# A change to a kernel

A Trainium2 kernel in raw Bass. Each change is traced through the code before it is run; then its result is given, and at the end why.

## The inputs

From the reference program:

~~~python
D_MODEL = 2048
BATCH = 1
SEQ = 256
DEPTH = 1
HEAD_DIM = 128
N_ATTN_HEADS = 8
ATTN_WIDTH = N_ATTN_HEADS * HEAD_DIM
CONV_CHANNELS = D_MODEL - ATTN_WIDTH
CONV_GROUPS = 8
MIX_WIDTH = ATTN_WIDTH + CONV_CHANNELS
IN_COLS = 3 * ATTN_WIDTH + 2 * CONV_CHANNELS
MOBA_BLOCK = 256
MOBA_TOPK = 3
Q_CHUNK = 64
CONV_WIDTH = 31
D_FF = 4 * D_MODEL
RMS_EPS = 1e-6
LN_EPS = 1e-5
DEPTH_2 = 2
GRID_W = 64
CTX_LEN = 256
HALF_DIM = HEAD_DIM // 2
AXIS_FREQS = HEAD_DIM // 4
ROPE_THETA = 10000.0
N_HEADS_A = 8
N_KV_A = 2
N_HEADS_B = 8
N_KV_B = 2
G_A = N_HEADS_A // N_KV_A
G_B = N_HEADS_B // N_KV_B
Q_BLOCK = 128
WINDOW = 128
BAND = Q_BLOCK + 2 * WINDOW
ATTN_SCALE = HEAD_DIM ** -0.5
NEG_INF = -1e30
Q_W = (N_HEADS_A + N_HEADS_B) * HEAD_DIM
KV_A_W = N_KV_A * HEAD_DIM
KV_B_W = N_KV_B * HEAD_DIM
KV_W = 2 * KV_A_W + 2 * KV_B_W
ATTN_WIDTH_2 = Q_W
EVEN_IN = Q_W + KV_W + ATTN_WIDTH_2
POOL_WIDTH = D_MODEL
POOL_SIZES = (2, 4, 8, 16)
N_POOL_GROUPS = len(POOL_SIZES)
EPS = 1e-6
def setup_inputs(seed=0):
    out = dict(first_inputs(seed))
    for name, value in second_inputs(seed + 1).items():
        if name != "x":
            out[name + "_2"] = value
    return out
def setup_inputs(seed=0):
    import zlib
    import numpy as np
    out = dict(_drawn_inputs(seed))
    spreads = {}
    factors = {'g_mix_pre': 2.945,
     'b_glu': 3.598,
     'ln_conv_g': 3.406,
     'ln_conv_b': 4.214,
     'g_mix_post': 3.649,
     'g_ffn_pre': 4.186,
     'g_ffn_post': 4.714,
     'ev_mod_b_2': 3.235,
     'ev_pre_g_2': 5.105,
     'ev_post_g_2': 22.478,
     'ev_q_norm_2': 8.0,
     'ev_k_norm_2': 8.0,
     'ev_sink_2': 8.0,
     'od_mod_b_2': 4.494,
     'od_pre_g_2': 4.745,
     'od_post_g_2': 23.053,
     'od_pool_scale_2': 3.255}
    for name, (base, spread) in spreads.items():
        noise = np.random.default_rng([zlib.crc32(name.encode()), seed]).standard_normal(out[name].shape)
        drawn = base * np.exp(spread * noise) if base else spread * noise
        out[name] = __import__('jax').numpy.asarray(drawn.astype(out[name].dtype))
    for name, factor in factors.items():
        out[name] = (out[name] * factor).astype(out[name].dtype)
    return out
~~~

## The kernel

This version passes the check below. Parts that the changes do not touch are left out, as marked.

~~~python
import math
from contextlib import ExitStack
import numpy as np
import concourse.bass as bass
import concourse.mybir as mybir
F32 = mybir.dt.float32
F32R = mybir.dt.float32r
ACT = mybir.ActivationFunctionType
ALU = mybir.AluOpType
AX = mybir.AxisListType
P = 128
T = 256
TT = T // P
D = 2048
KT = D // P
# ... lines 16 to 18 left out
KPS = KT // STEPS
SLOTS = 4
FT = BW // P
HEADS = 8
HD = 128
CONV_TILES = 8
TAPS = 31
# ... lines 26 to 38 left out
BLOCK, ACC = {}, {}
_b = _a = 0
for _name, _nb, _na in PRODUCTS:
    BLOCK[_name], ACC[_name] = _b, _a
# ... lines 43 to 55 left out
MOD_VECTORS = dict(MOD_UNITS)
# ... lines 57 to 76 left out
R0, R1, R2, R3, SCRATCH = 0, 4096, 8192, 10240, 11264
HPAD = T + PAD
UPAD = T + 2 * POOL_PAD
def build_program(nc, io, out):
# ... lines 81 to 85 left out
    with ExitStack() as ctx:
        def sb(name, shape, dt=F32):
            return ctx.enter_context(nc.sbuf_tensor(name, shape, dt))
        def sem(name):
            return ctx.enter_context(nc.semaphore(name))
# ... lines 91 to 94 left out
        mod_sum = sb("mod_sum", [P, 2, D])
        a_pair = sb("a_pair", [P, 2, KT, T], F32R)
        a_hi, a_lo = a_pair[:, 0], a_pair[:, 1]
        b_hi = sb("b_hi", [P, KT, T], F32R)
        b_lo = sb("b_lo", [P, KT, T], F32R)
# ... lines 100 to 122 left out
        banks = ctx.enter_context(nc.psum_tensor("banks", [P, 8, 512], F32))
        aux = banks[:, 4:8, :]
        two_banks = [banks[:, 2 * i:2 * i + 2, :].rearrange("p a n -> p (a n)") for i in range(4)]
        acc = two_banks[:2]
        wide_acc = [banks[:, 0:4, :], aux]
# ... lines 128 to 133 left out
        def view(off, *shape):
            n = math.prod(shape)
            v = scratch[:, off:off + n]
            if len(shape) == 2:
                v = v.rearrange("p (a b) -> p a b", a=shape[0])
            elif len(shape) == 3:
                v = v.rearrange("p (a b c) -> p a b c", a=shape[0], b=shape[1])
            return v
        Y = view(R0, TT, D)
        X = view(R1, TT, D)
        grow = view(R2, D)
        xy_junk = view(R3 + 512, 512).bitcast(mybir.dt.bfloat16).rearrange("p (t n) -> p t n", t=TT)
        junk = view(R3, 512).bitcast(mybir.dt.bfloat16).rearrange("p (t n) -> p t n", t=TT)
        qk_T = view(R0, 2 * HEADS, T)
        conv_in = view(R1, CONV_TILES, HPAD)
        v_tok1 = view(R1 + CONV_TILES * HPAD, TT, HEADS * HD)
        o = R1 + CONV_TILES * HPAD + TT * HEADS * HD
        sig = view(o, FT, T)
        prob1 = view(o, 2, 3 * P)
        rstd_b = ln_rstd[:].unsqueeze(1).to_broadcast([P, FT, T])
        token_diag = ln_rstd[:].rearrange("p (t n) -> p t n", t=TT)
        score1 = [aux[:, i, P:4 * P] for i in range(2)]
        seen = [slice(0, P), slice(P, 3 * P)]
        prob_T1 = view(o + 4 * T, 3 * P)
        out_acc = [acc[0][:, :], acc[1][:, :], aux[:, 0:2, :].rearrange("p a n -> p (a n)"), acc[1][:, :]]
        ln_mean = aux[:, 2, 0:T]
        ln_var = aux[:, 3, 0:T]
        head_o = table[:, 512:1024].rearrange("p (b t) -> p b t", b=2)
        conv_y = mod_sum[:, 1, :].rearrange("p (c t) -> p c t", c=CONV_TILES)
        conv_sq = view(R1, CONV_TILES, T)
        last_gained = mod_sum[:, 1, 0:BW]
        def y_part(before, tt, c):
            return last_gained if before == 0 and (tt, c) == (TT - 1, NBLK - 1) else Y[:, tt, span(BW * c, BW)]
        ff_sum = Y
# ... lines 168 to 174 stand in the diff
        ctx_cols = view(R0, KT, T)
        ctx_row = aux[:, 2, 0:T]
        ctx_junk = mod_sum[:, 1, :].bitcast(mybir.dt.bfloat16).rearrange("p (t n) -> p t n", t=TT)
        rope_t = [mod_sum[:, 1, 1024 * i:1024 * (i + 1)] for i in range(2)]
        rope_t_late = [mod_sum[:, 1, 1024 + 512 * i:1024 + 512 * (i + 1)] for i in range(2)]
        aux_high = aux[:, 2:4, :].rearrange("p a n -> p (a n)")
        kv_acc = [(acc[0][:, :], aux_high), (acc[1][:, :], acc[0][:, :])]
# ... lines 182 to 188 stand in the diff
        gated = view(R2, FT, T)
        mod_tmp = view(R2 + 2048, 4, T)
        silu_g = view(R0, KT, T)
        u_low = view(R0 + 1024, FT, T)
        u_pad = view(R2, FT, UPAD)
        win_a = view(R2 + FT * UPAD, FT, UPAD)
        win_b = mod_sum[:, 1, 0:FT * UPAD].rearrange("p (c t) -> p c t", c=FT)
        pooled = view(R0, FT, T)
        def col(name, i, n=1):
            c = COL[name]
            return cols[:, bass.ds(c + i, n)] if not isinstance(i, int) else cols[:, c + i:c + i + n]
# ... lines 200 to 210 left out
        mod_acc = sem("mod_acc")
# ... lines 212 to 250 left out
        ln_act = sem("ln_act")
        conv_hi = sem("conv_hi")
        conv_ready = sem("conv_ready")
        heads_hi = sem("heads_hi")
# ... lines 255 to 260 stand in the diff
        neg_max = sem("neg_max")
        exp_done = sem("exp_done")
        sum_ready = sem("sum_ready")
        inv_ready = sem("inv_ready")
# ... lines 265 to 267 left out
        pv_done = sem("pv_done")
# ... lines 269 to 286 left out
        q_T_ready = sem("q_T_ready")
# ... lines 288 to 300 left out
        def span(i, n):
            return slice(i, i + n) if isinstance(i, int) else bass.ds(i, n)
        def norm_bank(m, k):
            j = k // 2
            return aux[:, 2 + j % 2 if m == 3 else 3 if k == 1 else j % 4, T * (k % 2):T * (k % 2) + T]
        block = ctx.enter_context(nc.Block())
        HEAD1, HEAD2 = 0, HEADS
        @block.sync
        def _(sp):
# ... lines 310 to 316 left out
            def rows(first=0):
                return lambda k: slice(first + k, first + k + 4)
# ... lines 319 to 381 left out
            with sp.Fori(0, 4) as i:
# ... lines 383 to 392 left out
            with sp.Fori(2, 4) as i:
                load_block(BLOCK["evo"] + i, W, rows(), bass.ds(BW * i, BW))
            W = weights["od_w_in"]
            with sp.Fori(0, 8) as i:
# ... lines 397 to 404 left out
            with sp.Fori(2, 4) as i:
# ... lines 406 to 412 left out
        def _(pool):
            nc.gpsimd.memset(ones[:], 1.0).then_inc(ones_ready, 1)
            def load_half(unit, layer, part, kt, half):
                pool.wait_ge(mod_acc, MOD_STEP0[unit] + MOD_VECTORS[unit] * (2 * kt + half - 1))
                nc.gpsimd.dma_start(mod_raw[:, half, :],
                                    mod_w[layer][:, span(kt, 1), part * D + half * MH:part * D + (half + 1) * MH]
                                    ).then_inc(mod_in[half], 16)
# ... lines 420 to 428 left out
            def load_mod(unit, layer, part, first, last):
                if last == first + 1:
                    for half in range(2):
                        load_half(unit, layer, part, first, half)
                else:
                    with pool.Fori(first, last) as kt:
                        for half in range(2):
                            load_half(unit, layer, part, kt, half)
            pool.wait_ge(split_done, 8 + 4)
            first_loads("ev_gate", "ev", 2)
            load_mod("ev_gate", "ev", 2, 1, KT)
            first_loads("ev_shift", "ev", 0)
            load_mod("ev_shift", "ev", 0, 1, KT)
            first_loads("ev_scale", "ev", 1)
# ... lines 443 to 466 stand in the diff
        def _(act):
            def split_hi(b, steps):
                for s in steps:
                    act.wait_ge(step_done, 8 * b + s + 1)
                    if s % 2 == 0 and (s or not isinstance(b, int) or b):
                        act.wait_ge(raw_in[s // 2], 16 * (b + 1))
                    nc.scalar.activation(w_hi[:, s % SLOTS], raw[:, s // 2, KPS * (s % 2):KPS * (s % 2) + KPS, :],
                                         ACT.Copy).then_inc(hi_ready, 1)
# ... lines 475 to 486 left out
            def sums_of_squares(src, product, tiles=range(TT)):
                for tt in tiles:
                    nc.scalar.activation(product[:, tt, :], src[:, tt, :], ACT.Square, accum_out=norm_s[:, tt:tt + 1]).then_inc(ssq_ready, 1)
# ... lines 490 to 502 left out
            def norm_scaled(m, scale, hi, pairs):
                for j in pairs:
                    act.wait_ge(tr_done, KT // 2 * m + j + 1)
                    for k in (2 * j, 2 * j + 1):
                        nc.scalar.activation(hi[:, k, :], norm_bank(m, k), ACT.Copy, scale=scale[:, k:k + 1]).then_inc(norm_hi, 1)
            def first_column(m, scale, shift, hi):
# ... lines 509 to 514 left out
                nc.scalar.activation(hi[:, 1, :], mod_tmp[:, 1, :], ACT.Copy).then_inc(pair_tmp, 1)
            def pair_modulated(m, scale, shift, hi, pairs):
                for j in pairs:
# ... lines 518 to 526 left out
                    if j % 2 == 0:
                        act.wait_ge(norm_tmp, NORM_TMP0[m] + j)
                        nc.scalar.activation(hi[:, 2 * j:2 * j + 2, :], mod_tmp[:, 2 * j % 4:2 * j % 4 + 2, :], ACT.Copy).then_inc(norm_hi, 2)
# ... lines 530 to 533 left out
            def ctx_pair(j):
# ... lines 535 to 540 left out
                nc.scalar.activation(b_hi[:, 2 * j:2 * j + 2, :], mod_tmp[:, 2 * j % 4:2 * j % 4 + 2, :], ACT.Copy).then_inc(norm_hi, 2)
            def row_block(name, i, par, tiles=range(TT), tiles_done=0):
                act.wait_ge(acc_free, 2 + ACC[name] + i)
                for tt in tiles:
# ... lines 545 to 548 left out
                    nc.scalar.activation(junk[:, tt, :], acc[par][:, BW * tt:BW * (tt + 1)], ACT.Square,
                                         accum_out=ssq_part[:, tt, span(i, 1)]).then_inc(y_squared, 1)
# ... lines 551 to 576 left out
            for i in range(2):
# ... lines 578 to 583 left out
                nc.scalar.activation(sig, wide_low[0], ACT.Copy).then_inc(u_low_out, 1)
# ... lines 585 to 608 left out
            def ahead1(steps):
                for f in steps:
# ... lines 611 to 616 left out
                    nc.scalar.activation(w_hi[:, f % SLOTS], raw[:, unit % 4, KPS * half:KPS * half + KPS, :],
                                         ACT.Copy).then_inc(hi_ready, 1)
            def head_read1(h):
                act.wait_ge(pv_done, h + 3)
                if h >= 2:
                    act.wait_ge(heads_ready, h - 1)
                nc.scalar.activation(head_o[:, h % 2, :], aux[:, 3, 0:T], ACT.Copy).then_inc(head_copied, 1)
                act.wait_ge(head_copied, h + 1)
                nc.scalar.activation(b_hi[:, h, :], head_o[:, h % 2, :], ACT.Copy).then_inc(heads_hi, 1)
            def head_slot1(m):
                p = m % 2
                if m >= 1:
                    act.wait_ge(prob_tr, m)
                    nc.scalar.activation(prob_T1, aux[:, 2, 0:3 * P], ACT.Copy).then_inc(prob_T_ready, 1)
# ... lines 631 to 663 left out
            for k in range(CONV_TILES + 1):
# ... lines 665 to 667 left out
                if k:
                    act.wait_ge(conv_sq_ready, 2 + k)
                    nc.scalar.activation(b_hi[:, HEADS + k - 1, :], conv_sq[:, k - 1, :], ACT.Copy).then_inc(conv_hi, 1)
# ... lines 671 to 703 left out
            nc.scalar.activation(ln_rstd[:], aux[:, 0, 0:T], ACT.Copy).then_inc(rstd_ready, 1)
            def ff_hidden(g):
                for bi in range(4):
# ... lines 707 to 714 left out
                    nc.scalar.activation(hid, wide_low[bi % 2], ACT.Copy).then_inc(low_out, 1)
# ... lines 716 to 718 left out
                    nc.scalar.activation(b_hi[:, 4 * bi:4 * bi + FT, :], relu, ACT.Square).then_inc(hid_hi, 1)
# ... lines 720 to 769 left out
            def q_block(b, par, n):
                block_done(b)
                nc.scalar.activation(q_sb[n % 2], acc[par][:, :], ACT.Copy).then_inc(acc_free, 1)
            def head_squares(src, m):
                act.wait_ge(acc_free, 2 + ACC["evq"] + (m + 1 if m < 2 else 6))
                if m:
                    act.wait_ge(q_roped, 1 if m == 1 else 4)
                nc.scalar.activation(rope_t[0], src, ACT.Square).then_inc(q_sq, 1)
            def head_root(m):
                act.wait_ge(head_var, m + 1)
# ... lines 780 to 789 stand in the diff
                sums_of_squares(Y, ctx_junk, [tt])
            split_hi(b + 1, range(2))
            root("ctx")
            load_ctx_cols(0)
# ... lines 794 to 815 left out
            q_block(BLOCK["evq"] + 3, 1, 3)
            q_out(2)
            for m in range(2):
                b = BLOCK["evkv"] + m
# ... lines 820 to 825 stand in the diff
                kv = (kB_sb if m else q_sb[0]).rearrange("p (t n) -> p t n", t=4)
                for side in (range(2) if m == 0 else (1, 0)):
                    if m == 1 and side == 0:
                        split_hi(b + 1, [3])
                    a4 = kv_acc[m][side].rearrange("p (t n) -> p t n", t=TT)
                    nc.scalar.activation(kv[:, 2 * side:2 * side + 2, :], a4[:, :, 0:256], ACT.Copy)
                    nc.scalar.activation(v_tok2[:, 2 * side:2 * side + 2, 256 * m:256 * (m + 1)], a4[:, :, 256:512],
                                         ACT.Copy).then_inc(acc_free, 1)
# ... lines 834 to 837 left out
            def prob_copy(h, half, bank=2):
                act.wait_ge(prob_tr, HEADS + 2 * h + half + 1)
                nc.scalar.activation(prob_T2[:, 2 * half:2 * half + 2, :], aux[:, bank, :].rearrange("p (k t) -> p k t", t=T),
                                     ACT.Copy).then_inc(prob_T_ready, 1)
            def head_read(h):
                act.wait_ge(pv_done, HEAD2 + h + 3)
                nc.scalar.activation(q_T[:, span(h, 1), :], aux[:, 3, 0:T].rearrange("p (a t) -> p a t", a=1),
                                     ACT.Copy).then_inc(head_out, 1)
            def z_silu(i):
                block_done(Z + i)
                if not isinstance(i, int) or i > 0:
                    act.wait_ge(z_mul, i)
                nc.scalar.activation(z_gate, acc[0][:, :].rearrange("p (f t) -> p f t", f=FT), ACT.Silu).then_inc(acc_free, 1)
# ... lines 851 to 857 stand in the diff
                    ahead = Z + i + (j >= 2), (2 * j + 4) % STEPS
                    if j == 0 and not first:
                        z_silu(i - 1)
                    if not first or j >= 2:
                        head_read(h - 2)
                    if not first or j >= 1:
                        prob_copy(h - 1, 0)
                    act.wait_ge(neg_max, HEAD2 + h + 1)
                    for tt in range(TT):
                        e = nc.scalar.activation(prob2[:, p, tt, :], score2[p][:, 512 * tt:512 * (tt + 1)], ACT.Exp,
                                                 bias=soft[:, p, 2 + tt:3 + tt], scale=SCALE,
                                                 accum_out=soft[:, p, 4 + tt:5 + tt])
# ... lines 870 to 887 stand in the diff
            z_silu(3)
            split_hi(BLOCK["evo"], [4])
            head_read(15)
# ... lines 891 to 893 left out
            for n in range(4):
# ... lines 895 to 898 left out
                elif n < 3:
# ... lines 900 to 923 left out
            def u_round(g):
                act.wait_ge(u_pooled, g + 1)
                nc.scalar.activation(b_hi[:, FT * g:FT * (g + 1), :], pooled, ACT.Copy).then_inc(u_hi, 1)
            act.wait_ge(u_zero, 1)
            for g in range(4):
# ... lines 929 to 938 left out
                nc.scalar.activation(u_low, wide_low[g % 2], ACT.Copy).then_inc(low_out, 1)
# ... lines 940 to 943 left out
            for n in range(4):
# ... lines 945 to 955 left out
                nc.scalar.activation(silu_g[:, FT * n:FT * (n + 1), :], wide_low[n % 2], ACT.Copy).then_inc(low_out, 1)
            b = BLOCK["pool"]
            for g in range(4):
# ... lines 959 to 962 left out
                nc.scalar.activation(a_hi[:, FT * g:FT * (g + 1), :], gated, ACT.Copy).then_inc(p_hi, 1)
# ... lines 964 to 980 left out
        def _(dve):
# ... lines 982 to 986 left out
            def split_lo(b, steps):
                for s in steps:
                    dve.wait_ge(hi_ready, 8 * b + s + 1)
                    nc.vector.tensor_tensor(w_lo[:, s % SLOTS], raw[:, s // 2, KPS * (s % 2):KPS * (s % 2) + KPS, :],
                                            w_hi[:, s % SLOTS].bitcast(F32), ALU.subtract).then_inc(split_done, 1)
# ... lines 992 to 997 left out
            def each_ahead(b, between, last=8, first=0):
                for i in range(last):
                    if i >= first:
                        split_lo(b + (i >= 4), ((4 + i) % STEPS,))
                    between(i)
# ... lines 1003 to 1009 left out
            def mod_step(unit, kt, half):
                vectors = MOD_VECTORS[unit]
                dve.wait_ge(mod_in[half], 16 * (MOD_LOAD0[unit] // 2 + kt + 1))
                for v in range(vectors):
                    n = MOD_STEP0[unit] + vectors * (2 * kt + half) + v
                    c = silu_c[:, v, span(kt, 1)]
                    s = mod_sum[:, v, MH * half:MH * (half + 1)]
                    if isinstance(kt, int) and kt == 0:
                        nc.vector.tensor_scalar(s, mod_raw[:, half, :], c, None, ALU.mult).then_inc(mod_acc, 1)
                    else:
                        dve.wait_ge(mod_acc, n + 1 - 2 * vectors)
                        nc.vector.scalar_tensor_tensor(s, mod_raw[:, half, :], c, s, ALU.mult, ALU.add).then_inc(mod_acc, 1)
            def halves(unit, h0, n):
                for h in range(h0, h0 + n):
                    mod_step(unit, h // 2, h % 2)
# ... lines 1025 to 1028 left out
            def turn_parts(unit, v, part, sums_before, temp, first, count):
                n = TURN_END[unit] - 4 * (MOD_VECTORS[unit] - v)
                for i in range(first, first + count):
                    half = i // 2
                    if i == 0:
                        dve.wait_ge(mod_acc, MOD_END[unit])
                        if sums_before:
                            dve.wait_ge(mod_summed, sums_before)
                    if n + i:
                        dve.wait_ge(mod_turned, n + i)
                    if i % 2 == 0:
                        nc.vector.transpose(temp[half], mod_sum[:, v, MH * half:MH * (half + 1)]).then_inc(mod_turned, 1)
                    else:
                        nc.vector.tensor_reduce(mod_part[:, part, MH // 32 * half:MH // 32 * (half + 1)],
                                                temp[half].rearrange("p (b j) -> p b j", j=32), AX.X, ALU.add).then_inc(mod_turned, 1)
            raw_temp = [mod_raw[:, half, :] for half in range(2)]
# ... lines 1045 to 1061 left out
            def norm_scaled(m, scale, hi, lo, pairs):
                for j in pairs:
                    for k in (2 * j, 2 * j + 1):
                        dve.wait_ge(norm_hi, KT * m + (k + 1 if j == 0 else 2 * j + 2))
                        nc.vector.scalar_tensor_tensor(lo[:, k, :], norm_bank(m, k), scale[:, k:k + 1],
                                                       hi[:, k, :].bitcast(F32), ALU.mult, ALU.subtract).then_inc(a_ready, 1)
            def pair_modulated(m, scale, shift, hi, lo, pairs):
                for j in pairs:
# ... lines 1070 to 1079 left out
                    nc.vector.tensor_tensor(lo[:, 2 * j:2 * j + 2, :], tmp, hi[:, 2 * j:2 * j + 2, :].bitcast(F32),
                                            ALU.subtract).then_inc(a_ready, 2)
            def first_pair(m, scale, shift, hi, lo):
# ... lines 1083 to 1086 left out
                for k in range(2):
                    if k == 1:
                        dve.wait_ge(pair_tmp, m)
                    nc.vector.tensor_tensor(lo[:, k, :], mod_tmp[:, k, :], hi[:, k, :].bitcast(F32), ALU.subtract).then_inc(a_ready, 1)
# ... lines 1091 to 1120 left out
            def ctx_low(j):
                dve.wait_ge(norm_hi, KT * 3 + 2 * j + 2)
                nc.vector.tensor_tensor(b_lo[:, 2 * j:2 * j + 2, :], mod_tmp[:, 2 * j % 4:2 * j % 4 + 2, :],
                                        b_hi[:, 2 * j:2 * j + 2, :].bitcast(F32), ALU.subtract).then_inc(a_ready, 2)
# ... lines 1125 to 1153 left out
            def conv_taps(n):
                for o in range(tap_now[0], min(tap_now[0] + n, CONV_TILES * TAPS)):
                    pair, t, c = o // (2 * TAPS), o % (2 * TAPS) // 2, o % 2
                    ct = 2 * pair + c
                    src, y, w = conv_in[:, ct, t:t + T], conv_y[:, ct, :], col("w_dw", TAPS * ct + t)
# ... lines 1159 to 1190 left out
            def ahead1(f):
# ... lines 1192 to 1196 left out
                nc.vector.tensor_tensor(w_lo[:, f % SLOTS], raw[:, unit % 4, KPS * half:KPS * half + KPS, :],
                                        w_hi[:, f % SLOTS].bitcast(F32), ALU.subtract).then_inc(split_done, 1)
            def softmax1(m):
                p = m % 2
                s = score1[p]
                dve.wait_ge(scores, m + 1)
# ... lines 1203 to 1209 left out
            def head_low1(h):
                dve.wait_ge(heads_hi, h + 1)
                nc.vector.tensor_tensor(b_lo[:, h, :], head_o[:, h % 2, :], b_hi[:, h, :].bitcast(F32),
                                        ALU.subtract).then_inc(heads_ready, 1)
# ... lines 1214 to 1242 left out
            nc.vector.tensor_tensor(conv_y, conv_y, ln_rstd[:].unsqueeze(1).to_broadcast([P, CONV_TILES, T]),
                                    ALU.subtract).then_inc(ln_centre, 1)
# ... lines 1245 to 1258 left out
            for k in range(CONV_TILES):
                dve.wait_ge(conv_hi, k + 1)
                nc.vector.tensor_tensor(b_lo[:, HEADS + k, :], conv_sq[:, k, :], b_hi[:, HEADS + k, :].bitcast(F32),
                                        ALU.subtract).then_inc(conv_ready, 1)
# ... lines 1263 to 1386 left out
            def ff_mods(n):
                def turn(unit, part, sums_before, temp, p, start):
                    first, count = spread(p, start, start + 5 * MOD_VECTORS[unit], 4 * MOD_VECTORS[unit])
                    if count:
                        turn_parts(unit, first // 4, part + first // 4, sums_before, temp, first % 4, count)
                def go(i):
                    p = 8 * n + i
                    if 6 <= p < 28:
                        first, count = spread(p, 6, 28, 11)
# ... lines 1396 to 1420 left out
            def hidden_low(n):
                bi = n % 4
                dve.wait_ge(hid_hi, n + 1)
                nc.vector.tensor_tensor(b_lo[:, FT * bi:FT * (bi + 1), :], hid,
                                        b_hi[:, FT * bi:FT * (bi + 1), :].bitcast(F32), ALU.subtract).then_inc(hid_ready, 1)
# ... lines 1426 to 1508 left out
            def head_norm(m, src, gain):
                dve.wait_ge(q_sq, m + 1)
                link(nc.vector.tensor_reduce(head_s[:, 0:8], rope_t[0].rearrange("p (h d) -> p h d", h=8), AX.X, ALU.add))
                nc.vector.tensor_scalar(head_s[:, 0:8], head_s[:, 0:8], 1.0 / HD, RMS_EPS, ALU.mult, ALU.add).then_inc(head_var, 1)
                dve.wait_ge(head_std, m + 1)
                link(nc.vector.reciprocal(head_s[:, 8:16], head_s[:, 8:16]))
                link(nc.vector.tensor_tensor(src, src, head_s[:, 8:16].unsqueeze(2).to_broadcast([P, 8, HD]), ALU.mult))
                link(nc.vector.tensor_tensor(src, src, qk_gain[:, gain, :].unsqueeze(1).to_broadcast([P, 8, HD]), ALU.mult))
            def rope(src, heads, temps=rope_t, between=None):
                n = TT * heads * HD
                t1 = temps[0][:, 0:n].rearrange("p (t h d) -> p t h d", t=TT, h=heads)
                t2 = temps[1][:, 0:n].rearrange("p (t h d) -> p t h d", t=TT, h=heads)
                half = HD // 2
                cos = rope_cos.unsqueeze(2).to_broadcast([P, TT, heads, HD])
                sin = rope_sin.unsqueeze(2).to_broadcast([P, TT, heads, HD])
                nc.vector.tensor_tensor(t1, src, cos, ALU.mult)
                nc.vector.tensor_tensor(t2[:, :, :, 0:half], src[:, :, :, half:HD], sin[:, :, :, 0:half], ALU.mult)
                if between:
                    between()
                link(nc.vector.tensor_tensor(t2[:, :, :, half:HD], src[:, :, :, 0:half], sin[:, :, :, half:HD], ALU.mult))
                nc.vector.tensor_tensor(src, t1, t2, ALU.add).then_inc(q_roped, 1)
# ... lines 1530 to 1535 left out
            for n in range(3):
# ... lines 1537 to 1557 left out
                if n:
                    ctx_low(pairs[2])
                if n == 2:
                    halves("od_shift", 16, 1)
# ... lines 1562 to 1576 stand in the diff
                rope(kB_sb[:, 0:512].rearrange("p (t h d) -> p t h d", t=TT, h=2), 2, rope_t_late)
            Z = BLOCK["evz"]
            def z_gating(i):
                dve.wait_ge(head_out, 2 + 4 * (i + 1))
                dve.wait_ge(acc_free, 2 + ACC["evz"] + i + 1)
                heads = q_T[:, span(4 * i, FT), :]
                nc.vector.tensor_tensor(heads, heads, z_gate, ALU.mult).then_inc(z_mul, 1)
            def z_split(i):
                dve.wait_ge(z_hi, i + 1)
                nc.vector.tensor_tensor(b_lo[:, span(4 * i, FT), :], q_T[:, span(4 * i, FT), :],
                                        b_hi[:, span(4 * i, FT), :].bitcast(F32), ALU.subtract).then_inc(z_ready, 1)
            def head_slots(i, windowed, first=False):
                for j in range(4):
                    h = 4 * i + j
                    p = j % 2
                    ahead = Z + i + (j >= 2), (2 * j + 4) % STEPS
                    s3 = score2[p].rearrange("p (t k) -> p t k", t=TT)
                    dve.wait_ge(scores, HEAD2 + h + 1)
                    if windowed:
                        nc.vector.tensor_tensor(s3[:, :, 0:T], s3[:, :, 0:T], band, ALU.add).then_inc(biased, 1)
                        dve.wait_ge(biased, h + 1)
                    nc.vector.tensor_reduce(soft[:, p, 0:2], s3, AX.X, ALU.max).then_inc(head_max, 1)
                    dve.wait_ge(head_max, HEAD2 + h + 1)
                    if windowed:
                        nc.vector.tensor_scalar(soft[:, p, 2:4], soft[:, p, 0:2], -SCALE, neg_sink[:, span(h - 8, 1)],
                                                ALU.mult, ALU.min).then_inc(neg_max, 1)
                    else:
                        nc.vector.tensor_scalar(soft[:, p, 2:4], soft[:, p, 0:2], -SCALE, None, ALU.mult).then_inc(neg_max, 1)
                    if j == 1 and not first:
                        z_gating(i - 1)
                    if first and j == 0:
                        late_rope()
                    dve.wait_ge(exp_done, HEAD2 + h + 1)
                    if windowed:
                        nc.vector.tensor_tensor(soft[:, p, 4:6], soft[:, p, 4:6], soft[:, p, 6:8], ALU.add).then_inc(sum_ready, 1)
                        dve.wait_ge(sum_ready, h - 7)
                    nc.vector.reciprocal(soft[:, p, 0:2], soft[:, p, 4:6]).then_inc(inv_ready, 1)
                    dve.wait_ge(inv_ready, HEAD2 + h + 1)
# ... lines 1615 to 1629 stand in the diff
            split_lo(BLOCK["evo"], [5])
            z_split(3)
            def evo_beside(n):
                gate = each("od_gate", 4 * (n - 1), (1, 1, 0) if n == 3 else (1, 1, 1, 1)) if n else None
                def go(m):
                    if n == 0:
                        turn_parts("od_scale", 0, 1, 3, raw_temp, m, 1)
# ... lines 1637 to 1647 left out
            for n in range(4):
# ... lines 1649 to 1654 left out
                if n < NBLK - 1:
                    gained(2 * (NBLK + n), n, acc[(n + 1) % 2], gained_tile)
                    dve.wait_ge(gained_tile, TT * (NBLK + n + 1))
                    dve.sem_inc(acc_free, 1)
            def last_tile(tt):
                gained(2 * (2 * NBLK - 1), NBLK - 1, acc[0], gained_tile, [tt])
# ... lines 1661 to 1679 left out
            def pool_windows(g):
                size = POOL_SIZES[g]
                bufs = (win_a, win_b)
                def add(level):
                    w, out_of = 2 ** (level + 1), 8 - 2 ** level
                    lo, hi = POOL_PAD - out_of, POOL_PAD + T + out_of
                    src = bufs[(level + 1) % 2] if level else u_pad
                    if level == 0:
                        e = nc.vector.tensor_tensor(bufs[0][:, :, lo:hi], src[:, :, lo - 1:hi - 1], src[:, :, lo:hi], ALU.add)
                    else:
                        e = nc.vector.tensor_tensor(bufs[level % 2][:, :, lo:hi], src[:, :, lo - w // 4:hi - w // 4],
                                                    src[:, :, lo + w // 4:hi + w // 4], ALU.add)
                    link(e)
                def part(m):
# ... lines 1694 to 1702 left out
                    if m == 2:
                        mean = bufs[(levels - 1) % 2][:, :, POOL_PAD:POOL_PAD + T]
                        link(nc.vector.tensor_tensor(mean, mean, inv_cnt[:, g, :].unsqueeze(1).to_broadcast([P, FT, T]), ALU.mult))
                        nc.vector.tensor_tensor(pooled, mean, u_pad[:, :, POOL_PAD:POOL_PAD + T], ALU.subtract).then_inc(u_pooled, 1)
                    if m == 3:
                        dve.wait_ge(u_hi, g + 1)
                        nc.vector.tensor_tensor(b_lo[:, FT * g:FT * (g + 1), :], pooled, b_hi[:, FT * g:FT * (g + 1), :].bitcast(F32),
                                                ALU.subtract).then_inc(u_ready, 1)
# ... lines 1711 to 1733 left out
            for g in range(4):
# ... lines 1735 to 1750 left out
                nc.vector.tensor_tensor(a_lo[:, FT * g:FT * (g + 1), :], gated, a_hi[:, FT * g:FT * (g + 1), :].bitcast(F32),
                                        ALU.subtract).then_inc(p_ready, 1)
# ... lines 1753 to 1773 left out
        def _(pe):
            def step_feature(b, s, a2, hi, lo, first=None, tile_ready=None):
                first = s == 0 if first is None else first
                for t in range(KPS):
# ... lines 1778 to 1780 left out
                    for f in range(FT):
# ... lines 1782 to 1786 left out
                        last = nc.tensor.matmul(o, wl, hi[:, k, :], start=False, stop=t == KPS - 1, skip_group_check=True)
                return last
            def wide_step(b, s, rows, out, tile_ready=None):
# ... lines 1790 to 1799 left out
                if s % 2:
# ... lines 1801 to 1804 left out
                    for t in range(KPS):
                        last = both(t)
                else:
# ... lines 1808 to 1811 left out
                    for t in range(KPS):
                        last = low(t)
# ... lines 1814 to 1821 left out
            def step_tokens(b, s, a2, hi, lo, slot=None, tile_ready=None):
                slot = s % SLOTS if slot is None else slot
                for t in range(KPS):
# ... lines 1825 to 1827 left out
                    for tt in range(TT):
# ... lines 1829 to 1832 left out
                        last = nc.tensor.matmul(o, lo[:, k, P * tt:P * (tt + 1)], w_hi[:, slot, t, :], skip_group_check=True,
# ... lines 1834 to 1892 left out
            def norm_product(m, b, a, form, lead):
# ... lines 1894 to 1896 left out
                for s in range(STEPS):
# ... lines 1898 to 1900 left out
                    (wide_step(b, s, a_pair, wide_acc[0], tile_ready) if form is wide_step
                     else form(b, s, acc[0][:, :], a_hi, a_lo, tile_ready=tile_ready)).then_inc(step_done, 1)
# ... lines 1903 to 1922 left out
            pe.sem_inc(pv_done, 2)
# ... lines 1924 to 1928 left out
            def qkv_step(n, s):
# ... lines 1930 to 1934 left out
                form(b, s, acc[n % 2][:, :], a_hi, a_lo).then_inc(step_done, 1)
            def scores1(m):
# ... lines 1937 to 1942 left out
                e.then_inc(scores, 1)
# ... lines 1944 to 1948 left out
            def out_step(n):
# ... lines 1950 to 1959 left out
                step_tokens(BLOCK["out"], s, out_acc[column], b_hi, b_lo, n % SLOTS).then_inc(step_done, 1)
# ... lines 1961 to 1967 left out
            def weigh_v1(h):
# ... lines 1969 to 1975 left out
                e.then_inc(pv_done, 1)
# ... lines 1977 to 2017 left out
            def ff_outer(g, base, last=False):
                for bi in range(4):
                    product(BLOCK["ff"] + 8 * g + 4 + bi, ACC["ff"] + 8 * g + 4 + bi, outer_acc(FF_GROUPS - 1 if last else 0, bi),
                            step_tokens, b_hi, b_lo, hid_ready, FT, base, by_tile=last and bi == 3)
# ... lines 2022 to 2041 left out
            def q_transposes(n, tiles):
                pe.wait_ge(q_roped, n + 1)
                if n:
                    pe.wait_ge(q_T_ready, n)
                src = q_sb[n % 2] if n < 5 else kB_sb
                for x, (dst, s) in enumerate(tiles):
                    o = acc[1][:, P * dst:P * (dst + 1)] if n == 5 else aux[:, dst // 4, P * (dst % 4):P * (dst % 4 + 1)]
                    e = nc.tensor.transpose(o, src[:, P * s:P * (s + 1)], ident[:])
# ... lines 2050 to 2052 left out
            for n in range(4):
# ... lines 2054 to 2060 left out
                if n:
                    product(BLOCK["evq"] + n, ACC["evq"] + n, acc[n % 2], step_tokens, a_hi, a_lo, beside=ctx_beside)
# ... lines 2063 to 2066 left out
            for m in range(2):
                b = BLOCK["evkv"] + m
                x_acc, ctx_acc = kv_acc[m]
                pe.wait_ge(acc_free, ACC["evkv"] + 1 + m)
                for s in range(STEPS):
                    pe.wait_ge(split_done, 8 * b + s + 9)
                    step_tokens(b, s, x_acc, a_hi, a_lo)
                    if m == 1 and s == 0:
                        pe.wait_ge(acc_free, 2 + ACC["evkv"] + 1)
                    step_tokens(b, s, ctx_acc, b_hi, b_lo).then_inc(step_done, 1)
                    if s == 3:
                        q_transposes(3 + m, q_tiles if m == 0 else k_tiles)
            pe.wait_ge(q_T_ready, 5)
            Z = BLOCK["evz"]
            def prob_transposes(h, j, half, bank=2):
                p = j % 2
                pe.wait_ge(prob_ready, TT * (HEAD2 + h + 1))
                if bank == 2 and (half or not isinstance(h, int) or h > 0):
                    pe.wait_ge(prob_T_ready, HEADS + 2 * h + half)
                for k in range(2):
                    for tt in range(TT):
                        e = nc.tensor.transpose(aux[:, bank, T * k + P * tt:T * k + P * (tt + 1)],
                                                prob2[:, p, tt, P * (2 * half + k):P * (2 * half + k + 1)], ident[:])
                e.then_inc(prob_tr, 1)
            def weigh_v(h, i):
                pe.wait_ge(v_staged, i + 1)
                pe.wait_ge(prob_T_ready, HEADS + 2 * h + 2)
                pe.wait_ge(head_out, 2 + h)
                for k in range(4):
                    e = nc.tensor.matmul(aux[:, 3, 0:T], v_stage2[:, k, :], prob_T2[:, k, :], start=k == 0, stop=k == 3)
                e.then_inc(pv_done, 1)
            def z_step(i, s):
                pe.wait_ge(split_done, 8 * (Z + i) + s + 9)
                step_feature(Z + i, s, acc[0][:, :], a_hi, a_lo).then_inc(step_done, 1)
            def head_slots(i, first=False):
# ... lines 2102 to 2114 stand in the diff
                    if j == 0:
                        pe.wait_ge(acc_free, 1 + ACC["evz"] if first else 2 + ACC["evz"] + i)
                    z_step(i, 2 * j)
                    if first and j == 2:
                        pe.wait_ge(exp_done, HEAD2 + 2)
                        q_transposes(5, k_tiles)
                    if before:
                        prob_transposes(h - 1, j + 1, 1)
                    z_step(i, 2 * j + 1)
# ... lines 2124 to 2130 stand in the diff
                if s == 0:
                    prob_transposes(15, 3, 1, 0)
                if s == 1:
                    weigh_v(15, 3)
            for n in range(4):
                product(BLOCK["evo"] + n, ACC["evo"] + n, acc[(n + 1) % 2], step_tokens, b_hi, b_lo, z_ready, FT, 0,
                        beside=None if n else last_head, by_tile=n == 3)
                if n == 1:
                    sum_mod("od_scale", 2, 3)
# ... lines 2140 to 2143 left out
            with pe.Fori(0, 2) as i:
                for par in range(2):
                    wide_product(BLOCK["odg"] + 2 * i + par, ACC["odg"] + 2 * i + par, par)
            b = BLOCK["pool"]
            for g in range(4):
                pe.wait_ge(acc_free, ACC["pool"] + g + 1)
                pe.wait_ge(u_ready, g + 1)
                for x in range(2):
                    s = 2 * g + x
                    pe.wait_ge(split_done, 8 * b + s + 9)
                    step_feature(b, s, acc[g % 2][:, :], b_hi, b_lo, first=x == 0).then_inc(step_done, 1)
# ... lines 2155 to 2157 left out
            for n in range(4):
                product(BLOCK["odo"] + n, ACC["odo"] + n, acc[n % 2], step_tokens, a_hi, a_lo, p_ready, FT, 0, by_tile=n == 3)
def shape_constants():
# ... lines 2161 to 2164 left out
    freqs = HD // 4
# ... lines 2166 to 2216 left out
~~~

## The check

Each version is built for the chip and then run in the instruction-level simulator with its race detector on. The run must end, and the outputs must be finite and agree with the reference within bounds. A version can fail by a data race, a semaphore race, a deadlock, NaN or inf, wrong values, a read of memory that it has not written, or a refusal by the build. The simulator fills memory that was never written with NaN and refuses most reads of bytes that still belong to an earlier tile.

## Change 1, to the kernel above

~~~diff
--- before.py
+++ after.py
@@ -168,7 +168,8 @@
         relu = view(R2, FT, T)
         hid = view(R2 + FT * T, FT, T)
         q_T = view(R0, 16, T)
-        k_T = view(R1, 4, 512)
+        k_hi = [b_hi[:, 4 * i + 2:4 * i + 4, :] for i in range(4)]
+        k_lo = [b_lo[:, 4 * i + 2:4 * i + 4, :] for i in range(4)]
         v_tok2 = view(R1 + 2048, 4, 512)
         q_sb = [view(R2 + 1024 * i, 1024) for i in range(2)]
         kB_sb = view(R2 + 2048, 1024)
@@ -182,7 +183,6 @@
         CTX_PAIRS = ((0, 1), (2, 3, 4), (5, 6, 7))
         prob2 = mod_sum[:, 1, :].rearrange("p (b t k) -> p b t k", b=2, t=TT)
         prob_T2 = view(R2, 4, T)
-        q_stage2 = view(R2 + 1024, 2, T)
         v_stage2 = view(R2 + 1536, 4, HD)
         z_gate = view(R2 + 2048, FT, T)
         score2 = [aux[:, 0:2, :].rearrange("p a n -> p (a n)"), acc[1][:, :]]
@@ -255,6 +255,8 @@
         heads_ready = sem("heads_ready")
         q_staged = sem("q_staged")
         v_staged = sem("v_staged")
+        q_rounded = sem("q_rounded")
+        k_low = sem("k_low")
         scores = sem("scores")
         biased = sem("biased")
         head_max = sem("head_max")
@@ -443,24 +445,14 @@
             load_mod("ev_scale", "ev", 1, 1, KT)
             first_loads("od_shift", "od", 0)
             load_mod("od_shift", "od", 0, 1, KT)
-            def stage_q(h, par):
-                if not isinstance(h, int) or h >= 2:
-                    pool.wait_ge(scores, HEAD2 + h - 1)
-                nc.gpsimd.tensor_copy(q_stage2[:, par, :], q_T[:, span(h, 1), :].rearrange("p a t -> p (a t)")).then_inc(q_staged, 1)
-            def head_slots(i, slots):
-                for j in slots:
-                    stage_q(4 * i + j + 1, (j + 1) % 2)
-                    if j == 0:
-                        pool.wait_ge(pv_done, HEAD2 + 4 * i + 2)
-                        nc.gpsimd.tensor_copy(v_stage2, v_tok2[:, :, span(i * HD, HD)]).then_inc(v_staged, 1)
-                    for half in range(2):
-                        load_half("od_scale", "od", 1, 4 * i + j + 1, half)
-            pool.wait_ge(q_T_ready, 5)
-            stage_q(0, 0)
             first_loads("od_scale", "od", 1, "od_shift")
-            with pool.Fori(0, 3) as i:
-                head_slots(i, range(4))
-            head_slots(3, range(3))
+            load_mod("od_scale", "od", 1, 1, 5)
+            for h in range(15):
+                if h % 4 == 0:
+                    pool.wait_ge(pv_done, HEAD2 + h + 2)
+                    nc.gpsimd.tensor_copy(v_stage2, v_tok2[:, :, span(h // 4 * HD, HD)]).then_inc(v_staged, 1)
+                for piece in (range(10 + 2 * h, 12 + 2 * h) if h < 8 else range(h + 18, h + 19) if h < 14 else ()):
+                    load_half("od_scale", "od", 1, piece // 2, piece % 2)
             first_loads("od_gate", "od", 2, "od_scale")
             load_mod("od_gate", "od", 2, 1, KT)
         @block.scalar
@@ -780,10 +772,16 @@
                 nc.scalar.activation(head_s[:, 8:16], head_s[:, 0:8], ACT.Sqrt).then_inc(head_std, 1)
             def q_out(n):
                 act.wait_ge(q_tr, n + 1)
-                src = acc[1][:, :].rearrange("p (a n) -> p a n", a=2) if n == 5 else aux[:, 0:2, :]
-                dst = (q_T[:, FT * n:FT * (n + 1), :] if n < 4 else k_T[:, 2 * (n - 4):2 * (n - 4) + 2, :])
-                nc.scalar.activation(dst, src if n >= 4 else src.rearrange("p a (h t) -> p (a h) t", t=T),
-                                     ACT.Copy).then_inc(q_T_ready, 1)
+                if n < 4:
+                    nc.scalar.activation(q_T[:, FT * n:FT * (n + 1), :], aux[:, 0:2, :].rearrange("p a (h t) -> p (a h) t", t=T),
+                                         ACT.Copy).then_inc(q_T_ready, 1)
+                else:
+                    src = acc[1][:, :].rearrange("p (a n) -> p a n", a=2) if n == 5 else aux[:, 0:2, :]
+                    for a in range(2):
+                        e = nc.scalar.activation(k_hi[2 * n - 8 + a], src[:, a, :].rearrange("p (a t) -> p a t", a=2), ACT.Copy)
+                    e.then_inc(q_T_ready, 1)
+            def round_q(h, tile):
+                nc.scalar.activation(b_hi[:, span(tile, 1), :], q_T[:, span(h, 1), :], ACT.Copy).then_inc(q_rounded, 1)
             b = BLOCK["evq"]
             for tt in range(TT):
                 act.wait_ge(x_in, 48)
@@ -820,6 +818,8 @@
                 split_hi(b, range(4, 8))
                 q_out(3 + m)
                 if m == 1:
+                    round_q(0, 0)
+                    round_q(1, 1)
                     nc.scalar.activation(root_one[:], ones[:, 0:1], ACT.Exp)
                 split_hi(b + 1, range(4 if m == 0 else 3))
                 block_done(b)
@@ -851,7 +851,7 @@
             def z_round(i):
                 act.wait_ge(z_mul, i + 1)
                 nc.scalar.activation(b_hi[:, span(4 * i, FT), :], q_T[:, span(4 * i, FT), :], ACT.Copy).then_inc(z_hi, 1)
-            def head_slots(i, windowed, first=False):
+            def head_slots(i, windowed, first=False, last=False):
                 for j in range(4):
                     h = 4 * i + j
                     p = j % 2
@@ -870,18 +870,20 @@
                     if windowed:
                         e = nc.scalar.activation(soft[:, p, 6:8], soft[:, p, 2:4], ACT.Exp, bias=col("sink", h - 8))
                     e.then_inc(exp_done, 1)
+                    if not first or j >= 1:
+                        prob_copy(h - 1, 1)
+                    if j < 2 or not last:
+                        round_q(h + 2, 4 * (i + j // 2) + j % 2)
                     split_hi(ahead[0], [ahead[1]])
                     if first and j == 2:
                         q_out(5)
-                    if not first or j >= 1:
-                        prob_copy(h - 1, 1)
                     if j == 2 and not first:
                         z_round(i - 1)
                     split_hi(ahead[0], [ahead[1] + 1])
             head_slots(0, False, True)
             head_slots(1, False)
-            with act.Fori(2, 4) as i:
-                head_slots(i, True)
+            head_slots(2, True)
+            head_slots(3, True, last=True)
             prob_copy(15, 0)
             head_read(14)
             prob_copy(15, 1, 0)
@@ -1562,15 +1564,30 @@
                 split_lo(b + 2, [3])
             dve.wait_ge(acc_free, 2 + ACC["evq"] + 4)
             rope(q_sb[1].rearrange("p (t h d) -> p t h d", t=TT, h=FT), FT)
-            each_ahead(BLOCK["evkv"], lambda i: halves("od_shift", 17 + i + i // 3 + i // 7, 2 if i % 3 == 2 or i == 6 else 1))
+            each_ahead(BLOCK["evkv"], lambda i: halves("od_shift", 17 + 2 * i - i // 7, 2 if i < 7 else 1))
             dve.wait_ge(acc_free, 2 + ACC["evkv"] + 2)
             head_norm(2, q_sb[0].rearrange("p (h d) -> p h d", h=8), 1)
             rope(q_sb[0][:, 0:512].rearrange("p (t h d) -> p t h d", t=TT, h=2), 2)
+            def keys_low(m):
+                dve.wait_ge(q_T_ready, 5 + m)
+                src = aux[:, 0:2, :] if m == 0 else acc[1][:, :].rearrange("p (a n) -> p a n", a=2)
+                for a in range(2):
+                    e = nc.vector.tensor_tensor(k_lo[2 * m + a], src[:, a, :].rearrange("p (a t) -> p a t", a=2),
+                                                k_hi[2 * m + a].bitcast(F32), ALU.subtract)
+                e.then_inc(k_low, 1)
+            def query_low(h, tile):
+                dve.wait_ge(q_rounded, h + 1)
+                nc.vector.tensor_tensor(b_lo[:, span(tile, 1), :], q_T[:, span(h, 1), :], b_hi[:, span(tile, 1), :].bitcast(F32),
+                                        ALU.subtract).then_inc(q_staged, 1)
             def last_keys_beside(i):
-                if i < 3:
-                    halves("od_shift", 28 + (i + 1 if i else 0), 1 if i else 2)
-                elif i < 7:
-                    turn_parts("od_shift", 0, 0, 3, raw_temp, i - 3, 1)
+                if i == 4:
+                    keys_low(0)
+                    query_low(0, 0)
+                    query_low(1, 1)
+                if i < 4:
+                    turn_parts("od_shift", 0, 0, 3, raw_temp, i, 1)
+                else:
+                    halves("od_scale", 2 * i - 8, 2)
             each_ahead(BLOCK["evkv"] + 1, last_keys_beside)
             def late_rope():
                 dve.wait_ge(acc_free, 2 + ACC["evkv"] + 4)
@@ -1615,15 +1632,20 @@
                     for tt in range(TT):
                         nc.vector.tensor_scalar(prob2[:, p, tt, :], prob2[:, p, tt, :], soft[:, p, tt:tt + 1], None,
                                                 ALU.mult).then_inc(prob_ready, 1)
+                    if first and j == 2:
+                        keys_low(1)
                     split_lo(ahead[0], [ahead[1]])
-                    mod_step("od_scale", 4 * i + j, 0)
+                    if h < 14:
+                        query_low(h + 2, 4 * (i + j // 2) + j % 2)
+                    halves("od_scale", 2 * h + 8 if h < 8 else h + 16, 1)
                     if j == 3 and not first:
                         z_split(i - 1)
                     split_lo(ahead[0], [ahead[1] + 1])
-                    mod_step("od_scale", 4 * i + j, 1)
+                    if h < 8:
+                        halves("od_scale", 2 * h + 9, 1)
             head_slots(0, False, True)
             head_slots(1, False)
-            with dve.Fori(2, 4) as i:
+            for i in range(2, 4):
                 head_slots(i, True)
             split_lo(BLOCK["evo"], [4])
             z_gating(3)
@@ -2102,13 +2124,18 @@
                 for j in range(4):
                     h = 4 * i + j
                     before = not first or j >= 1
-                    if first and j in (1, 3):
+                    if first and j in (0, 3):
+                        pe.wait_ge(k_low, 1 + j // 3)
+                    if first and j == 1:
                         pe.wait_ge(acc_free, 2 + ACC["evz"])
-                        pe.wait_ge(q_T_ready, 6 if j == 3 else 5)
                     pe.wait_ge(q_staged, h + 1)
                     for tt in range(TT):
-                        e = nc.tensor.matmul(score2[j % 2][:, 512 * tt:512 * (tt + 1)], q_stage2[:, j % 2, P * tt:P * (tt + 1)],
-                                             k_T[:, span(i, 1), :].rearrange("p a t -> p (a t)"), start=True, stop=True)
+                        out = score2[j % 2][:, 512 * tt:512 * (tt + 1)]
+                        qh = b_hi[:, 4 * i + j % 2, P * tt:P * (tt + 1)]
+                        nc.tensor.matmul(out, qh, k_hi[i].rearrange("p a t -> p (a t)"), start=True, stop=False)
+                        nc.tensor.matmul(out, qh, k_lo[i].rearrange("p a t -> p (a t)"), start=False, stop=False)
+                        e = nc.tensor.matmul(out, b_lo[:, 4 * i + j % 2, P * tt:P * (tt + 1)], k_hi[i].rearrange("p a t -> p (a t)"),
+                                             start=False, stop=True)
                     e.then_inc(scores, 1)
                     if before:
                         prob_transposes(h - 1, j + 1, 0)
@@ -2124,7 +2151,7 @@
                     if before:
                         weigh_v(h - 1, i - 1 if j == 0 else i)
             head_slots(0, True)
-            with pe.Fori(1, 4) as i:
+            for i in range(1, 4):
                 head_slots(i)
             prob_transposes(15, 3, 0)
             def last_head(s):
~~~

### Trace

1. Hunks in order.
 - `k_T` becomes `k_hi[i]`/`k_lo[i]`, tiles 4i+2..4i+3 of `b_hi`/`b_lo`.
 - `q_stage2` (R2+1024) goes.
 - Semaphores `q_rounded` and `k_low` are new.
 - Pool: query staging and the wait on `q_T_ready` 5 go. `od_scale` loads are rescheduled and `v_stage2` is copied at h = 0, 4, 8, 12.
 - ACT: `q_out` writes `k_hi`; `round_q` is new; `prob_copy(h-1, 1)` moves earlier; the loop is unrolled.
 - DVE: `od_shift` halves, its turn and the `od_scale` halves are respread; `keys_low` and `query_low` are new.
 - PE: `k_low` waits; three matmuls per score tile; the loop is unrolled.

2. Do the keys overwrite context tiles that PE still reads? For evkv m=1, `step_tokens(b, s, ctx_acc, b_hi, b_lo)` reads tiles KPS·s onward, two per step. `q_transposes(4)` is issued after s==3, when tiles 0..7 have been used. `q_out(4)` waits `q_tr` 5 and writes tiles 2,3 and 6,7. `round_q(0, 0)` and `round_q(1, 1)` write tiles 0 and 1. The Trainium skill (TensorE) has matmuls completing in program order, so `q_tr` covers those reads. `q_out(5)` writes tiles 10,11 and 14,15 after the whole product. Closed.

3. Query tiles: `round_q(h+2, 4*(i+j//2)+j%2)`. For h=0 this is head 2 to tile 0; h=2 is head 4 to tile 4; h=7 is head 9 to tile 9; h=13 is head 15 to tile 13. PE reads `4*i+j%2`: head 2 reads 0, head 4 reads 4, head 9 reads 9, head 15 reads 13. They agree. Tile 0's earlier reader, head 0, is finished because ACT has waited `neg_max` for h, which follows `scores` for h. `query_low` follows DVE's own `scores` wait and `q_rounded` h+1. There are 2+14 rounds and 2+14 lows, which matches `q_staged` up to 16.

4. `z_round(i-1)` and `z_split(i-1)` overwrite tiles 4(i-1)..4(i-1)+3 in slots 2 and 3 of group i, after scores of group i-1 ended. Closed by the `neg_max` and `scores` waits.

5. Banks. `keys_low(0)` reads `aux[:, 0:2]` after `q_T_ready` 5, when ACT's read has ended; evkv m=1 writes only `acc`, and head 0's score into those banks waits `k_low` 1. `keys_low(1)` reads `acc[1]` after `q_T_ready` 6, and head 3 waits `k_low` 2. No collision.

6. Cycles. At slot 2 of group 0, DVE waits `q_T_ready` 6. ACT reaches `q_out(5)` after `prob_copy(1, 1)`, `round_q` and a split whose slot is freed by PE's z step 4. PE reaches the transposes and half-1 transposes with weights split in earlier slots. Nothing in that chain needs DVE's later work. At evkv+1, `keys_low(0)` sits in `between(4)`, after low parts for steps 4..7 are issued, so PE can run to step 3 and its transposes. No cycle.

7. The Pool wait on `q_T_ready` 5 is gone; who protects `v_tok2` for the first copy? `load_mod("od_scale", ..., 1, 5)` ends with half 9, waiting for `mod_acc` at STEP0+8, so DVE has done halves 0..7. DVE does those in `between(4..7)`, after `keys_low(0)` waited `q_T_ready` 5. ACT wrote the m=0 values before that. Later copies wait `pv_done`. Closed.

8. `od_scale` halves: i=4..7 gives 0..7; h=0..7 gives 2h+8 and 2h+9, so 8..23; h=8..15 gives h+16, so 24..31. All 32 occur once. Pool loads 0,1, then 2..9, then 10..25, then 26..31. Each is loaded before its use. Closed.

9. `od_shift` halves. The printed lines place half 16 before this with `halves("od_shift", 16, 1)`. The old expression gives 17, 18, 19-20, 21, 22, 23-24, 25-26, 27, followed by 28-29, 30, 31: complete. The new one is `17 + 2 * i - i // 7` with count `2 if i < 7 else 1`:
 - i=0: 17,18
 - i=3: 23,24
 - i=6: 29,30
 - i=7: 17+14-1 = 30, count 1.
Half 30 is taken twice and half 31 never. The following block goes straight to `turn_parts("od_shift", ...)`, so nothing supplies half 31.

10. Does the duplicate stall? It increments `mod_acc` once, as half 31 would, so `MOD_END` is reached and the turn proceeds. Its `mod_in[0]` wait is already met. No hang. In value terms, the first half of `mod_sum[:, 0]` receives the kt=15 product twice, and the second half lacks it; the shift vector is wrong.

11. Is the duplicate ordered after the first half 30? `mod_sum[:, 1]` serves as `rope_t`, and the turn names only v=0, so this unit has one vector. The duplicate reads and writes `s = mod_sum[:, 0, 0:MH]` after `dve.wait_ge(mod_acc, n + 1 - 2 * vectors)`. With n = STEP0+30 that is STEP0+29, which completes half 28. The first execution of half 30 posts STEP0+31. In normal alternation the previous writer of `s` is two steps back and this wait covers it; here the previous writer is the immediately preceding mod step, and it is not covered.

12. Could another wait cover it? Between them stands only `split_lo(b + 1, (3,))`, waiting `hi_ready`. ACT produces that through `split_hi(b+1, range(4))` for m=0, gated by `step_done` of evkv step 7, whose low weights DVE split at i=3, and by earlier loads and `q_tr` 4. None follows DVE's second mod step at i=6. So no semaphore path orders the first write of half 30 with the duplicate's read.

13. The Trainium skill (VectorE) says the DRAIN does not make a same-engine read-after-write safe, and that a semaphore or one intervening DVE op removed staleness in measurement. One `split_lo` does intervene here, so silicon may read fresh data. The kernel's own two-step `mod_acc` wait also has an op between, which suggests that the detector needs a semaphore. That is an inference, not a printed rule.

14. Ranking. The first event met is the unordered read and write of `mod_sum[:, 0, 0:MH]` at i=7 of evkv, which a race detector should report as the run reaches it. Behind it, certain on every schedule, is the wrong shift. The reworked keys and queries show no fault. The forecast is a data race, with wrong values as the alternative.

Verdict before the run: it fails with a data race (chance of passing: 3 in 100).

### Result

The version failed with a data race.

~~~text
RaceCondition: Single-core race (core 0)
READ(mod_sum) without proper synchronization with prior op WRITE(mod_sum) which is DVE instruction #1189, but this READ is only synchronized with DVE instructions through #1186.
Prior Instruction I-5989 : DVE TensorScalarPtr wait:S[mod_acc]>=189 out=[dt.float32@mod_sum_set:[[4096, 128], [1, 1024]]] in=[dt.float32@mod_raw_set:[[2048, 128], [1, 1024]], dt.float32@silu_c_set+15:[[32, 128], [1, 1]], dt.float32@mod_sum_set:[[4096, 128], [1, 1024]]] op0=AluOpType.mult reverse0=False op1=AluOpType.add reverse1=False apply_transpose=False is_tensor_scalar_addr=False is_scalar_tensor_tensor=True is_tensor_tensor_scan=False negate_second_output=False  update:S[mod_acc]++1
Current Instruction I-5994 : DVE TensorScalarPtr wait:S[mod_acc]>=189 out=[dt.float32@mod_sum_set:[[4096, 128], [1, 1024]]] in=[dt.float32@mod_raw_set:[[2048, 128], [1, 1024]], dt.float32@silu_c_set+15:[[32, 128], [1, 1]], dt.float32@mod_sum_set:[[4096, 128], [1, 1024]]] op0=AluOpType.mult reverse0=False op1=AluOpType.add reverse1=False apply_transpose=False is_tensor_scalar_addr=False is_scalar_tensor_tensor=True is_tensor_tensor_scan=False negate_second_output=False  update:S[mod_acc]++1
~~~

## Trying a fix

Steps 9 and 11 found it: I-5989 and I-5994 both read `silu_c_set+15` and wait for `mod_acc` 189, so half 30 runs twice. That wait reaches DVE #1186, not the write #1189. The start must be 17 + 2i, so that i = 7 takes half 31.

~~~diff
--- before.py
+++ after.py
@@ -1565,5 +1565,5 @@
             dve.wait_ge(acc_free, 2 + ACC["evq"] + 4)
             rope(q_sb[1].rearrange("p (t h d) -> p t h d", t=TT, h=FT), FT)
-            each_ahead(BLOCK["evkv"], lambda i: halves("od_shift", 17 + 2 * i - i // 7, 2 if i < 7 else 1))
+            each_ahead(BLOCK["evkv"], lambda i: halves("od_shift", 17 + 2 * i, 2 if i < 7 else 1))
             dve.wait_ge(acc_free, 2 + ACC["evkv"] + 2)
             head_norm(2, q_sb[0].rearrange("p (h d) -> p h d", h=8), 1)
~~~

The calls now take halves 17 to 30 in pairs and 31 alone, each once. Half 31 works on the other half of `mod_sum`, and its wait covers half 29, its previous writer. The number of `mod_acc` increments stays the same, so the turn and the Pool loads keep their counts. No space is added. The risk is a second fault behind this one, in the reworked keys, queries or `od_scale` schedule; their recount shows none in the printed lines. Chance of passing: 84 in 100.

The patched version passed the check.

The run confirms that the corrected start index is enough for the simulator and its race detector. The patched version was not run on a chip. The patch cures the fault: each half from 17 to 31 is summed once, with no wait added and no part of the change given up. In the simulator, the pass also shows no second fault in the reworked keys, queries and `od_scale` schedule.

## Why change 1 failed

The rule, from the message, is that the read must be synchronized with the DVE write before it; queue order is not enough. Before the change every half occurred once and the two halves of the vector alternated, so the previous writer was always two steps back, where the wait of `mod_step` reaches.

A chip would be harmed: by the code's arithmetic one half takes the kt=15 product twice and the other lacks it (not run). The race alone may be harmless there, by the measurement that the trace cites.

The trace in hindsight. Step 9 decided the case by running the new index to i=7, and step 11 turned the repeated half into the race. Step 11 took one vector for this unit from the turn, with the constants left out; the instruction numbers bear it out, since between #1186 and #1189 there is room only for one `split_lo` and a single step for half 29. Step 13 guessed that the detector wants a semaphore even with a DVE op between; the message settles that it does. The wrong shift vector of step 10 is the same index fault, and the patched version does not have it. Steps 2 to 8 cleared the rest of the change; the pass of the patched version agrees for the simulator.

To carry over. When accumulation steps are respread over loop slots by a closed-form index, list every index through the last trip and check that each occurs once. A wait that looks two steps back on the same buffer protects only while the two halves alternate.
